# A change to a kernel

A Trainium2 kernel in Tile. Each change is traced through the code before it is run; then its result is given, and at the end why.

## The inputs

From the reference program:

~~~python
D_MODEL = 1024
BATCH = 1
SEQ = 256
DEPTH = 2
D_RNN = 1024
RNN_BLOCKS = 16
RNN_BLOCK = D_RNN // RNN_BLOCKS
CONV_A = 4
LRU_C = 8.0
HEAD_DIM = 64
ATTN_GROUPS = ((128, 1), (512, 4), (2048, 16))
N_GROUPS = len(ATTN_GROUPS)
HEADS_PER_GROUP = 4
N_ATTN_HEADS = N_GROUPS * HEADS_PER_GROUP
D_ATTN = N_ATTN_HEADS * HEAD_DIM
D_ATTN_OUT = HEADS_PER_GROUP * HEAD_DIM
ROT_DIM = HEAD_DIM // 4
ROPE_THETA = 500000.0
Q_BLOCK = 128
RWKV_HEAD = 64
D_RWKV = 1024
N_RWKV_HEADS = D_RWKV // RWKV_HEAD
DECAY_LORA = 64
AAA_LORA = 64
GATE_LORA = 128
MV_LORA = 32
RWKV_GN_EPS = 64e-5
N_SHIFT = 3 * D_RWKV + DECAY_LORA + AAA_LORA + GATE_LORA
N_BRANCH = 3
IN_SPLITS = (D_RNN, D_RNN, D_ATTN, D_ATTN, D_ATTN, N_SHIFT, N_BRANCH * D_MODEL)
N_IN = sum(IN_SPLITS)
RWKV_SPLITS = (D_RWKV, D_RWKV, D_RWKV, DECAY_LORA, AAA_LORA, GATE_LORA)
D_FF = 2816
CONV_F = 3
ALPHA = (2 * DEPTH) ** 0.25
BETA = (8 * DEPTH) ** -0.25
LN_EPS = 1e-5
~~~

The reference program's inputs, by name, type and shape:

~~~text
x: float32 [1, 256, 1024]
c: float32 [1, 1024]
positions: int32 [1, 256]
mod_w: float32 [2, 1024, 6144]
mod_b: float32 [2, 6144]
w_in: float32 [2, 1024, 10752]
w_in_vres: float32 [1, 1024, 32]
conv_a_w: float32 [2, 4, 1024]
conv_a_b: float32 [2, 1024]
lru_wa: float32 [2, 16, 64, 64]
lru_ba: float32 [2, 1024]
lru_wx: float32 [2, 16, 64, 64]
lru_bx: float32 [2, 1024]
lru_lambda: float32 [2, 1024]
rwkv_mu: float32 [2, 3328]
mu_vres: float32 [1, 32]
w0: float32 [2, 1024]
w2: float32 [2, 64, 1024]
a0: float32 [2, 1024]
a2: float32 [2, 64, 1024]
g2: float32 [2, 128, 1024]
v0: float32 [1, 1024]
v2: float32 [1, 32, 1024]
k_k: float32 [2, 1024]
k_a: float32 [2, 1024]
r_k: float32 [2, 16, 64]
ln_x_w: float32 [2, 1024]
ln_x_b: float32 [2, 1024]
proj_a: float32 [2, 1024, 1024]
proj_b: float32 [2, 256, 1024]
proj_c: float32 [2, 1024, 1024]
w_o: float32 [2, 1024, 1024]
ln1_w: float32 [2, 1024]
ln1_b: float32 [2, 1024]
ffn_up: float32 [2, 1024, 5632]
ffn_conv_w: float32 [2, 3, 5632]
ffn_conv_b: float32 [2, 5632]
ffn_down: float32 [2, 2816, 1024]
ln2_w: float32 [2, 1024]
ln2_b: float32 [2, 1024]
~~~

## The kernel

This version passes the check below. Parts that the changes do not touch are left out, as marked.

~~~python
import math
from contextlib import ExitStack
import numpy as np
import concourse.bass as bass
import concourse.tile as tile
from concourse import mybir
from concourse._compat import with_exitstack
import concourse._compat as _compat
def _quiet(msg, *args, **kwargs):
    pass
_compat.warn_once_per_call_stack = _quiet
_compat.log.warn_once_per_call_stack = _quiet
try:
    bass.log.warn_once_per_call_stack = _quiet
except Exception:
    pass
F32 = mybir.dt.float32
F32R = mybir.dt.float32r
I32 = mybir.dt.int32
AF = mybir.ActivationFunctionType
OP = mybir.AluOpType
AX = mybir.AxisListType
PSUM = bass.MemoryType.PSUM
DRAM = bass.MemoryType.DRAM
S = 256
D = 1024
L = 2
NFF = 22
ALPHA = (2 * L) ** 0.25
KAPPA = math.exp(-0.5)
NEG = -1e30
_PCOLS = [("conv_w", 32), ("conv_b", 8), ("ba", 8), ("bx", 8), ("lam", 8), ("mu", 26), ("w0", 8), ("a0", 8),
          ("k_k", 8), ("k_a", 8), ("r_k", 8), ("lnx_w", 8), ("lnx_b", 8), ("ln1_w", 8), ("ln1_b", 8),
          ("fw", 132), ("fb", 44), ("ln2_w", 8), ("ln2_b", 8), ("mod_b", 48), ("v0", 8), ("mu_v", 1)]
_POFF = {}
# ... lines 36 to 39 left out
NPC = _n
DEBUG = None
WB = 3
TRACE = None
NW = 4
NS2 = 54
NT1 = 16
_TABLES = {AF.Exp: ("exp", "lnexp"), AF.Ln: ("lnexp",), AF.Tanh: ("exp", "gelu", "silu"), AF.Sqrt: ("sqrt",),
           AF.Silu: ("silu",), AF.Gelu_apprx_tanh: ("gelu",), AF.Sin: ("silu",)}
class Flow:
    LAT = 0.2
    SLACK = 3.0
    class Stream:
        def __init__(self, name, gen, prio):
            self.name, self.gen, self.prio = name, gen, prio
            self.dep = self.end = 0.0
            self.wait = None
    def __init__(self):
        self.t = {"PE": 0.0, "ACT": 0.0, "DVE": 0.0, "POOL": 0.0}
        self.done, self.side, self.dense = {}, [], None
        self.cur = self.Stream("", None, 0)
        self.tables = None
    def charge(self, eng, us):
        c = self.cur
        self.t[eng] = max(self.t[eng], c.dep) + us
        c.end = max(c.end, self.t[eng])
    def table(self, func):
        need = _TABLES.get(func)
        if need is not None and self.tables not in need:
            self.tables = need[0]
            self.t["ACT"] += 1.3
    def sync(self, us=0.0):
        self.cur.dep = max(self.cur.dep, self.cur.end + self.LAT + us)
    def mark(self, *key):
        self.done[key] = self.cur.end
    def spawn(self, name, gen, prio):
        s = self.Stream(name, gen, prio)
        s.dep = s.end = self.cur.end
        self.side.append(s)
        self.side.sort(key=lambda z: z.prio)
    def ready(self, s):
        if s.wait is not None:
            if s.wait not in self.done:
                return None
            s.dep = max(s.dep, self.done[s.wait] + self.LAT)
            s.wait = None
        return s.dep
    def step(self, s):
# ... lines 88 to 94 left out
        except StopIteration:
            self.mark(*s.name)
            if s is self.dense:
                self.dense = None
            else:
                self.side.remove(s)
        self.cur = old
    def run(self, gen):
        self.dense = self.Stream(("dense",), gen, 9)
        while self.dense is not None or self.side:
# ... lines 105 to 107 left out
            for s in self.side:
# ... lines 109 to 113 left out
                deps.append((max(d, now), s))
            else:
                s = self.dense
                d = self.ready(s) if s is not None else None
                if d is None or d > now:
                    if d is not None:
# ... lines 120 to 123 left out
class Eng:
    def __init__(self, eng, key, flow):
        self.eng, self.key, self.flow = eng, key, flow
    def __getattr__(self, name):
        f = getattr(self.eng, name)
        def call(*a, **k):
            r = f(*a, **k)
            if TRACE is not None:
                TRACE.append((r.ins.name, self.key))
            o = a[0] if a else k["out"]
            n = 1
            for d in o.shape[1:]:
# ... lines 136 to 143 left out
            elif self.key == "DVE":
                us = 0.08 + 1.04e-3 * n
            else:
                us = 0.1 + 2e-3 * n
            self.flow.charge(self.key, us)
# ... lines 149 to 153 left out
def hybrid_kernel(ctx: ExitStack, tc: tile.TileContext, x, c, positions, mod_w, w_in, w_qkv, w_vres, lru, lora, g2w,
                  v2w, params, w_pa, w_pb, w_pc, w_o, w_up, w_dn, out):
    nc = tc.nc
    fl = Flow()
    V, SC, G, T = Eng(nc.vector, "DVE", fl), Eng(nc.scalar, "ACT", fl), Eng(nc.gpsimd, "POOL", fl), Eng(nc.tensor, "PE", fl)
    const = ctx.enter_context(tc.tile_pool(name="const", bufs=1))
    sb = ctx.enter_context(tc.tile_pool(name="sb", bufs=1))
    wp = ctx.enter_context(tc.tile_pool(name="wp", bufs=3))
    pm = ctx.enter_context(tc.tile_pool(name="pm", bufs=3, space=PSUM))
    px = ctx.enter_context(tc.tile_pool(name="px", bufs=3, space=PSUM))
    dram = ctx.enter_context(tc.tile_pool(name="dram", bufs=2, space=DRAM))
    ctx.enter_context(tc.manual_schedule())
    def mmt():
        return pm.tile([128, 512], F32, name="mm")
    def aux():
        return px.tile([128, 512], F32, name="aux")
    def faux():
        return px.tile([128, 512], F32, name="faux", bufs=2)
    def s2(shape, name, dtype=F32):
        return sb.tile(shape, dtype, name=name, tag="s2", bufs=NS2)
    def t1(shape, name, dtype=F32):
        return sb.tile(shape, dtype, name=name, tag="t1", bufs=NT1)
    def preload():
        nc.scalar.preload_act_table_set("natural_log_exp_and_others")
        fl.table(AF.Ln)
    def flat(t):
        return t.rearrange("p a t -> p (a t)")
    def rows(p):
        return slice(64 * p, 64 * p + 64)
    def c4(t):
        return t.rearrange("p (c t) -> p c t", c=4)
    def par(l, name, i, n=1, rows=128):
        o = _POFF[name] + i
        return P[l][:rows, o:o + n]
    def xs(X, t):
        return X[t // 2][:, t % 2]
    def load_x(src):
        X = [s2([128, 2, S], f"X{i}") for i in range(4)]
        for i in range(4):
            nc.sync.dma_start(X[i], src[:, 2 * i:2 * i + 2])
        return X
    pending, flying = [], []
    wlist, wstate = [], {"dma": 0, "prep": 0, "take": 0, "used": 0}
    wtiles, wready = {}, {}
    def w_dma():
        i = wstate["dma"]
        src, n = wlist[i]
        w = wp.tile([128, 1024], F32, name="w32", bufs=NW)
        nc.sync.dma_start(w[:, :n], src)
        wtiles[i] = w
        wstate["dma"] += 1
    def w_prep():
# ... lines 206 to 211 left out
        hi = wp.tile([128, 1024], F32R, name="whi", bufs=WB)
        lo = wp.tile([128, 1024], F32R, name="wlo", bufs=WB)
# ... lines 214 to 219 left out
    def w_load():
        while wstate["dma"] < min(wstate["prep"] + NW - (len(flying) or bool(pending)), len(wlist)):
            w_dma()
    def more():
        w_load()
        while wstate["prep"] < min(wstate["used"] + WB, len(wlist)):
            if wstate["prep"] == wstate["dma"]:
                w_load()
            w_prep()
    def take():
        more()
        i = wstate["take"]
        wstate["take"] += 1
        fl.cur.dep = wready.pop(i)
        return wtiles.pop(i)
    def used():
        wstate["used"] += 1
    s_bc = const.tile([128, D], F32, name="s_bc")
    nc.sync.dma_start(s_bc, bass.AP(tensor=c.tensor, offset=c.offset, ap=[[0, 128], [1, D]]))
    P = []
    for l in range(L):
        p = const.tile([128, NPC], F32, name=f"par{l}")
        nc.gpsimd.dma_start(p, params[l])
        P.append(p)
    pos = const.tile([128, 2], I32, name="pos")
    nc.gpsimd.dma_start(pos, positions)
    modv = [const.tile([128, 48], F32, name=f"modv{l}") for l in range(L)]
    zero = const.tile([128, 1], F32, name="zero")
# ... lines 248 to 250 left out
    for l in range(L):
        b = const.tile([128, 48], F32, name=f"modb{l}")
# ... lines 253 to 257 left out
    def mod_dma(l, n):
        w = wp.tile([128, 1024], F32, name="w32", bufs=NW)
        nc.sync.dma_start(w, mod_w[l, n])
        return w
    def mod_dot(l, n, w):
        V.tensor_tensor_reduce(w, w, s_bc, 0.5 if n // 8 == 2 else 1.0, modb[l][:, n:n + 1], OP.mult, OP.add,
                               modv[l][:, n:n + 1])
    def tick():
        if flying:
            mod_dot(*flying.pop(0))
        if pending and wstate["dma"] - wstate["prep"] + len(flying) < NW:
            k = pending.pop(0)
            flying.append((*k, mod_dma(*k)))
    def new_h():
        return (sb.tile([128, 8, S], F32R, name="hh"), sb.tile([128, 8, S], F32R, name="hl"))
    def split(hi, lo, src):
        SC.activation(hi, src, AF.Copy)
        fl.sync()
        V.tensor_tensor(lo, src, hi.bitcast(F32), OP.subtract)
    def split_h(hh, hl, t, src, sc, bi):
        h = t1([128, S], "h32")
        G.tensor_scalar(h, src, sc, bi, OP.mult, OP.add)
        SC.activation(hh[:, t], src, AF.Identity, scale=sc, bias=bi)
        fl.sync()
        V.tensor_tensor(hl[:, t], h, hh[:, t].bitcast(F32), OP.subtract)
    H = {}
    def start():
        X = None
        order = [n for t in range(8) for n in (t, 8 + t)]
        ws = [mod_dma(0, n) for n in order[:2]]
        X = load_x(x)
        ws += [mod_dma(0, n) for n in order[2:4]]
        H[0, 0] = new_h()
        for i, n in enumerate(order):
            mod_dot(0, n, ws.pop(0))
            if i + 4 < 16:
                ws.append(mod_dma(0, order[i + 4]))
            else:
                w_dma()
            if n >= 8:
                t = n - 8
                split_h(*H[0, 0], t, xs(X, t), modv[0][:, n:n + 1], modv[0][:, t:t + 1])
    K = {}
    def consts_a():
        ident = const.tile([128, 128], F32, name="ident")
# ... lines 303 to 305 left out
        maskA = const.tile([128, 128], F32, name="maskA")
# ... lines 307 to 313 left out
        ones_d = const.tile([128, 128], F32, name="ones_d")
        V.memset(ones_d, 1.0 / D)
        blk1 = const.tile([128, 128], F32, name="blk1")
        blkm = const.tile([128, 128], F32, name="blkm")
        blkc = const.tile([128, 128], F32, name="blkc")
# ... lines 319 to 323 left out
        epsc = const.tile([128, 3], F32, name="epsc")
# ... lines 325 to 327 left out
        mb0 = const.tile([128, 1], F32, name="mb0")
# ... lines 329 to 331 left out
        pi = const.tile([128, 1], I32, name="pi")
        G.iota(pi, pattern=[[0, 1]], base=0, channel_multiplier=1)
        V.tensor_scalar(pi, pi, 3, None, OP.bitwise_and)
        pf = const.tile([128, 1], F32, name="pf")
# ... lines 336 to 338 left out
        eye4 = const.tile([128, 8, 32], F32, name="eye4")
# ... lines 340 to 342 left out
        for l in range(L):
            o = const.tile([128, 27], F32, name=f"omu{l}")
# ... lines 345 to 347 left out
            for nm in ("w0", "a0", "v0", "ba", "bx", "k_a"):
                o = const.tile([128, 8], F32, name=f"h_{nm}{l}")
                V.tensor_scalar(o, par(l, nm, 0, 8), 0.5, None, OP.mult)
                K[nm, l] = o
            o = const.tile([128, 8], F32, name=f"omka{l}")
            V.tensor_scalar(o, K["k_a", l], -1.0, 1.0, OP.mult, OP.add)
            K["omka", l] = o
    def consts_b():
        am = [const.tile([128, 3, 128], F32, name=f"am{i}") for i in range(2)]
# ... lines 357 to 374 left out
        posf = const.tile([128, 2], F32, name="posf")
        V.tensor_copy(posf, pos)
        invf = const.tile([128, 8], F32, name="invf")
# ... lines 378 to 381 left out
        ang = const.tile([128, 2, 8], F32, name="ang")
# ... lines 383 to 385 left out
        TWO_PI = 2 * math.pi
# ... lines 387 to 389 left out
        for name, shift in (("cos", 0.25), ("sin", 0.0)):
            n = const.tile([128, 2, 8], F32, name="n" + name)
            r = const.tile([128, 2, 8], F32, name="t" + name)
# ... lines 393 to 400 left out
            PI = 3.1415925
# ... lines 402 to 407 left out
        for l in range(L):
            lam = par(l, "lam", 0, 8)
            t = const.tile([128, 6, 8], F32, name=f"sp{l}")
# ... lines 411 to 432 left out
            yield
    jobs = []
    def job(srcs, body, pre=None, mod=None):
        wlist.extend(srcs)
        jobs.append((body, pre, mod))
    def dense():
        for body, pre, mod in jobs:
            if pre is not None:
                pre()
            yield from body()
            if mod is not None:
                if mod != "":
                    pending.append(mod)
                tick()
    def mm3(ps, W, act, koff, k0, nk, n0, width, first, last, need=None):
        hi, lo = W
        for k in range(nk):
            if need is not None and (*need, k) not in fl.done:
                yield (*need, k)
            ah, al = act(k0 + k)
            o = (koff + k) * width + n0
            wh, wl = hi[:, o:o + 128], lo[:, o:o + 128]
            T.matmul(ps, wh, ah, start=first and k == 0, stop=False)
            T.matmul(ps, wh, al, start=False, stop=False)
            T.matmul(ps, wl, ah, start=False, stop=last and k == nk - 1)
            yield
    def after_pe():
        fl.cur.dep = fl.cur.end = fl.t["PE"]
    def feat(src, act, post, pre=None, need=None, mod=None, hneed=None):
        def body():
            for z in need or ():
                if z not in fl.done:
                    yield z
            W = take()
            ps = mmt()[:, :S]
            yield from mm3(ps, W, act, 0, 0, 8, 0, 128, True, True, hneed)
            used()
            after_pe()
            post(ps)
        job([(src, 1024)], body, pre, mod)
    def pairs(ls):
        return lambda k: (ls()[k // 2][0][:, k % 2], ls()[k // 2][1][:, k % 2])
    v_first = dram.tile([4, 128, 2, S], F32, name="v_first", bufs=1)
    Xs = {}
    def layer(l):
        E = {}
        def act1(k):
            hh, hl = H[l, 0]
            return hh[:, k], hl[:, k]
        def act2(k):
            hh, hl = H[l, 1]
            return hh[:, k], hl[:, k]
        def shifted(dst, ps, mu_ap, om_ap, rows=128):
            SC.activation(dst, ps[:rows], AF.Identity, scale=om_ap)
            fl.sync()
            V.scalar_tensor_tensor(dst[:, 1:], ps[:rows, :S - 1], mu_ap, dst[:, 1:], OP.mult, OP.add)
        def loras():
            def post_l(ps):
                zl = sb.tile([128, S], F32, name="zl")
                shifted(zl, ps, par(l, "mu", 24), K["omu", l][:, 24:25])
                fl.sync()
                SC.activation(zl[0:64], zl[0:64], AF.Tanh)
                E["zl"] = zl
                fl.mark("zl", l)
            def post_g(ps):
                zg = sb.tile([128, S], F32, name="zg")
                shifted(zg, ps, par(l, "mu", 25), K["omu", l][:, 25:26])
                fl.sync()
                SC.activation(zg, zg, AF.Tanh, scale=0.5)
                fl.sync()
                V.tensor_scalar(zg, zg, 0.5, 0.5, OP.mult, OP.add)
                E["zg"] = zg
# ... lines 505 to 507 left out
            if l:
                def body():
                    hi, lo = take()
                    ps = mmt()[0:32, :S]
                    for k in range(8):
                        ah, al = act1(k)
                        wh, wl = hi[:, 32 * k:32 * k + 32], lo[:, 32 * k:32 * k + 32]
                        T.matmul(ps, wh, ah, start=k == 0, stop=False)
                        T.matmul(ps, wh, al, start=False, stop=False)
                        T.matmul(ps, wl, ah, start=False, stop=k == 7)
                        yield
                    used()
                    after_pe()
                    zv = sb.tile([32, S], F32, name="zv")
                    shifted(zv, ps, par(l, "mu_v", 0, rows=32), K["omu", l][:32, 26:27], rows=32)
                    E["zv"] = zv
                    fl.mark("zv", l)
                job([(w_vres, 256)], body)
        def zc(qt, need=None):
            for off, nm_ in ((8, "k"), (0, "r"), (16, "v")):
                for k in range(2):
                    i = off + 2 * qt + k
                    def post(ps, i=i, k=k, nm_=nm_):
                        if k == 0:
                            E[nm_, qt] = s2([128, 2, S], nm_)
                        shifted(E[nm_, qt][:, k], ps, par(l, "mu", i), K["omu", l][:, i:i + 1])
                        fl.mark(nm_, l, qt, k)
                        if l == 0 and nm_ == "v" and k == 1:
                            nc.gpsimd.dma_start(v_first[qt], E["v", qt])
                    feat(w_in[l, 16 + i], act1, post, need=need)
        def branch_c(qt):
            ident, blk1, epsc = K["ident"], K["blk1"], K["epsc"]
# ... lines 540 to 551 left out
            for w_ in range(2):
# ... lines 553 to 557 left out
                for j in range(2):
                    T0 = 2 * qt + j
                    if w_ == 0:
                        SC.activation(cum[:, j, :, 1:], c4(ps[:, S * j:S * j + S]), AF.Tanh, scale=0.5,
                                      bias=K["w0", l][:, T0:T0 + 1])
                    else:
                        SC.activation(a_[:, j], ps[:, S * j:S * j + S], AF.Tanh, scale=0.5, bias=K["a0", l][:, T0:T0 + 1])
                yield
# ... lines 566 to 588 left out
            ce = sb.tile([128, 2, 4], F32, name="ce", bufs=4)
            V.tensor_copy(ce, cum[:, :, :, 64])
            BK = [s2([128, 4, 2, 64], f"BK{j}") for j in range(2)]
            KR = [s2([128, 4, 2, 64], f"KR{j}") for j in range(2)]
# ... lines 593 to 627 left out
            UV = [s2([128, 4, 2, 64], f"UV{p}") for p in range(2)]
# ... lines 629 to 649 left out
            AL = [s2([128, 4, 2, 64], f"AL{p}") for p in range(2)]
            AR = [s2([128, 4, 2, 64], f"AR{p}") for p in range(2)]
# ... lines 652 to 666 left out
            D1 = dram.tile([4, 8, 32, 32], F32, name="D1")
# ... lines 668 to 677 left out
            KB = [s2([128, 2, 4, 64], f"KB{p}") for p in range(2)]
# ... lines 679 to 690 left out
            NP = sb.tile([128, 32, 32], F32, name="NP", bufs=1)
# ... lines 692 to 695 left out
            VS = t1([128, 8, 32], "VS")
# ... lines 697 to 718 left out
            XT = s2([128, 8, 64], "XT")
# ... lines 720 to 744 left out
            Y = s2([128, 2, S], "Y")
            Sp = None
            def bank():
                return aux().rearrange("p (j i) -> p j i", j=8)[:, :2]
            for c_ in range(4):
# ... lines 750 to 757 left out
                R = t1([128, 2, 64], "R")
# ... lines 759 to 769 left out
                if c_ < 3:
# ... lines 771 to 775 left out
                    if c_:
                        V.tensor_tensor(Sn, Sp, ce[:, :, c_:c_ + 1].to_broadcast([128, 2, 64]), OP.mult)
                        fl.sync()
                        V.tensor_tensor(Sn, Sn, ps, OP.add)
                    else:
                        fl.sync()
                        V.tensor_copy(Sn, ps)
# ... lines 783 to 820 left out
        def qkv():
            for j in range(9):
                kind, g = divmod(j, 3)
                def body(j=j, kind=kind):
                    ps = mmt()
                    Ws = [take(), take()]
                    hh, hl = H[l, 0]
                    for tk in range(2):
                        po = ps[:, S * tk:S * tk + S]
                        for kk in range(8):
                            (hi, lo), k = Ws[kk // 4], kk % 4
                            wh, wl = hi[:, 256 * k:256 * k + 256], lo[:, 256 * k:256 * k + 256]
                            ah, al = hh[:, kk, 128 * tk:128 * tk + 128], hl[:, kk, 128 * tk:128 * tk + 128]
                            T.matmul(po, ah, wh, start=kk == 0, stop=False)
                            T.matmul(po, ah, wl, start=False, stop=False)
                            T.matmul(po, al, wh, start=False, stop=kk == 7)
                            yield
                            if tk and k == 3:
                                used()
                                more()
                    after_pe()
                    t = s2([128, 2, 4, 64], ("q", "k", "v")[kind] + "t")
                    SC.activation(t.rearrange("p a h d -> p (a h d)"), ps, AF.Copy, scale=0.125 if kind == 0 else 1.0)
                    E["qkv", j] = t
                    fl.mark("qkv", l, j)
                job([(w_qkv[l, 2 * j], 1024), (w_qkv[l, 2 * j + 1], 1024)], body)
        def rotary():
            yield ("consts",)
            for j in range(6):
# ... lines 850 to 854 left out
                rt = sb.tile([128, 4, 2, 4, 8], F32, name="rt", bufs=1)
# ... lines 856 to 866 left out
                fl.sync()
                tr = s2([128, 2, 2, 128], "qT" if j < 3 else "kT")
                SC.activation(tr, pt, AF.Copy)
                E["T", j] = tr
            yield ("qkv", l, 8)
            E["yb"] = s2([128, 2, 4, 64], "yb")
            E["den"] = sb.tile([128, 2, 4, 4], F32, name="den")
# ... lines 874 to 888 left out
        def attn(a):
            den, yb = E["den"], E["yb"]
            for h in (2 * a, 2 * a + 1):
                r0 = 64 * (h % 2)
                for tt_ in range(2):
                    keys = [0] if tt_ == 0 else [0, 1]
                    scs = []
                    nm = sb.tile([128, 3], F32, name="nm", bufs=4)
                    for i, sk in enumerate(keys):
# ... lines 898 to 903 left out
                        V.tensor_tensor_reduce(sc.rearrange("p g s -> p (g s)"), ps[:, :384],
                                               K["am"][0 if sk == tt_ else 1].rearrange("p g s -> p (g s)"), 1.0, NEG,
                                               OP.add, OP.max, nm[:, i:i + 1])
                        scs.append(sc)
                        yield
                    if len(keys) == 2:
                        V.tensor_tensor(nm[:, 0:1], nm[:, 0:1], nm[:, 1:2], OP.max)
                    V.tensor_scalar(nm[:, 2:3], nm[:, 0:1], -1.0, None, OP.mult)
# ... lines 912 to 917 left out
                    for i, sk in enumerate(keys):
# ... lines 919 to 924 left out
                        if i == 0:
                            if len(keys) == 2:
                                V.tensor_tensor(den[:, tt_, h, 0:1], den[:, tt_, h, 0:1], den[:, tt_, h, 1:2], OP.add)
                            V.reciprocal(den[:, tt_, h, 2:3], den[:, tt_, h, 0:1])
                        yield
                    n = 0
                    for i, sk in enumerate(keys):
                        for g in range(3):
                            T.matmul(pt[:, 384:448], pTs[i][:, g], E["qkv", 6 + g][:, sk, h], start=n == 0,
                                     stop=n == 3 * len(keys) - 1)
                            n += 1
                    fl.sync()
                    V.tensor_scalar(yb[:, tt_, h], pt[:, 384:448], den[:, tt_, h, 2:3], None, OP.mult)
                    yield
        def lru_in(hf):
            for k in range(4):
                j = 4 * hf + k
                def post(ps, j=j, k=k):
                    if k % 2 == 0:
                        E["xc", hf, k // 2] = s2([128, 2, S], "xc")
                    x_ = E["xc", hf, k // 2][:, k % 2]
                    SC.activation(x_, ps, AF.Identity, scale=par(l, "conv_w", j), bias=par(l, "conv_b", j))
                    fl.sync()
                    for d in range(1, 4):
                        V.scalar_tensor_tensor(x_[:, d:], ps[:, :S - d], par(l, "conv_w", 8 * d + j), x_[:, d:],
                                               OP.mult, OP.add)
                    fl.mark("xa", l, hf, k)
                feat(w_in[l, j], act1, post, need=[("B", l)] if k == 0 and hf == 0 else None)
            for k in range(4):
                def post(ps, k=k):
                    if k % 2 == 0:
                        E["ge", hf, k // 2] = s2([128, 2, S], "ge")
                    SC.activation(E["ge", hf, k // 2][:, k % 2], ps, AF.Gelu_apprx_tanh)
                    fl.mark("ga", l, hf, k)
                feat(w_in[l, 8 + 4 * hf + k], act1, post)
# ... lines 960 to 962 left out
            w = [s2([128, 2, 2, 128], "wg") for _ in range(2)]
            for q in range(2):
                G.memset(w[q], 0.0)
                for k in range(2):
                    for p in range(2):
                        nc.sync.dma_start(w[q][64 * p:64 * p + 64, :, k, 64 * p:64 * p + 64],
                                          lru[l, k, p, :, 4 * hf + 2 * q:4 * hf + 2 * q + 2])
            def pair(name):
                return [s2([128, 2, S], name) for _ in range(2)]
            cc, z = K["sp", l]
            rr, ii, tt = pair("rr"), pair("ii"), pair("tt")
            for k in range(4):
                yield ("xa", l, hf, k)
                j = 4 * hf + k
                q, e = k // 2, k % 2
                xc = E["xc", hf, q]
                pr = faux()
                T.matmul(pr[:, :S], w[q][:, e, 0], xc[:, e], start=True, stop=True)
                T.matmul(pr[:, S:], w[q][:, e, 1], xc[:, e], start=True, stop=True)
                fl.sync()
                SC.activation(rr[q][:, e], pr[:, :S], AF.Tanh, scale=0.5, bias=K["ba", l][:, j:j + 1])
                SC.activation(ii[q][:, e], pr[:, S:], AF.Tanh, scale=0.5, bias=K["bx", l][:, j:j + 1])
                SC.activation(tt[q][:, e], rr[q][:, e], AF.Tanh, scale=z[:, j:j + 1], bias=z[:, j:j + 1])
                yield
                V.scalar_tensor_tensor(ii[q][:, e], ii[q][:, e], 1.0, xc[:, e], OP.add, OP.mult)
            for k in range(4):
                j = 4 * hf + k
                SC.activation(rr[k // 2][:, k % 2], rr[k // 2][:, k % 2], AF.Exp, scale=cc[:, j:j + 1], bias=cc[:, j:j + 1])
            yield
            for q in range(2):
                a2 = s2([128, 2, S], "a2")
                SC.activation(a2, rr[q], AF.Square)
                fl.sync()
                V.scalar_tensor_tensor(tt[q], a2, 1.0, tt[q], OP.add, OP.mult)
                yield
            for q in range(2):
                SC.activation(tt[q], tt[q], AF.Sqrt, scale=0.25)
            yield
            for q in range(2):
                xc = E["xc", hf, q]
                V.tensor_tensor(ii[q], ii[q], tt[q], OP.mult)
                for e in range(2):
                    V.tensor_tensor_scan(xc[:, e], rr[q][:, e], ii[q][:, e], 0.0, OP.mult, OP.add)
                yield
            for q in range(2):
                yield ("ga", l, hf, 2 * q + 1)
                ge, xc = E["ge", hf, q], E["xc", hf, q]
                V.tensor_tensor(ge, ge, xc, OP.mult)
                yield
                yah, yal = s2([128, 2, S], "yah", F32R), s2([128, 2, S], "yal", F32R)
                split(yah, yal, ge)
                E.setdefault("yA", []).append((yah, yal))
                yield
        def branch_a_all():
            for hf in range(2):
                yield from branch_a(hf)
        first, last = 1, 2
        E["mhl"] = []
        def gate_job(br, n, mod):
            def post(ps):
                gs = t1([128, S], "gs")
                SC.activation(gs, ps, AF.Tanh, scale=0.5)
                E["gs", br, n] = gs
            feat(w_in[l, 42 + 8 * br + n], act1, post, mod=mod)
        def merge_add(br, n, pp):
            gs = E.pop(("gs", br, n))
            if br == first and n % 2 == 0:
                E["mg", n // 2] = s2([128, 2, S], "mg")
            g = E["mg", n // 2][:, n % 2]
            if br == first:
                V.scalar_tensor_tensor(g, gs, 1.0, pp, OP.add, OP.mult)
                return
            V.scalar_tensor_tensor(gs, gs, 1.0, pp, OP.add, OP.mult)
            def rest():
                V.tensor_tensor(g, g, gs, OP.add)
                yield
                if br == last:
                    if n % 2 == 0:
                        E["mhl"].append((s2([128, 2, S], "mh", F32R), s2([128, 2, S], "ml", F32R)))
                    mh, ml = E["mhl"][n // 2]
                    split(mh[:, n % 2], ml[:, n % 2], g)
                    fl.mark("m", l, n)
            fl.spawn(("mrg", l, br, n), rest(), 0)
        def proj_job(br, n, wd, need, mod):
            ls = {0: lambda: E["yA"], 2: lambda: E["ycs"]}[br]
            feat(wd[l, n], pairs(ls), lambda ps: merge_add(br, n, ps), need=need, mod=mod)
        def pb_job(i, mod):
            def body():
                if ("B", l) not in fl.done:
                    yield ("B", l)
                W = take()
                for n in range(4 * i, 4 * i + 4):
                    ps = mmt()[:, :S]
                    yield from mm3(ps, W, pairs(lambda: E["yB"]), 0, 0, 2, 128 * (n % 4), 512, True, True)
                    if n % 4 == 3:
                        used()
                    after_pe()
                    merge_add(1, n, ps)
            job([(w_pb[l, i], 1024)], body, mod=mod)
        def yc_split():
            E["ycs"] = []
            for n in range(4):
                yield ("C", l, n)
                E["ycs"].append((s2([128, 2, S], "ych", F32R), s2([128, 2, S], "ycl", F32R)))
                split(*E["ycs"][-1], E["yc", n])
                yield
        class Stats:
            def __init__(self):
                self.sm = t1([128, S], "lsum")
                self.sq = t1([128, S], "lsq")
                self.ps = aux()
        def residual(key, t, ps, gt):
            if t == 0:
                E["st", key] = Stats()
            st, X = E["st", key], Xs[l]
            xt = xs(X, t)
            V.scalar_tensor_tensor(xt, ps, modv[l][:, gt * 8 + t:gt * 8 + t + 1], xt, OP.mult, OP.add)
            def rest():
                ones_d = K["ones_d"]
                if t == 0:
                    SC.activation(st.sq, xt, AF.Square)
                    return
                q = t1([128, S], "sqt")
                SC.activation(q, xt, AF.Square)
                if t < 7:
                    V.tensor_tensor(st.sm, xs(X, 0) if t == 1 else st.sm, xt, OP.add)
                    yield
                    V.tensor_tensor(st.sq, st.sq, q, OP.add)
                else:
                    T.matmul(st.ps[:, :S], ones_d, st.sm, start=True, stop=False)
                    T.matmul(st.ps[:, :S], ones_d, xt, start=False, stop=True)
                    T.matmul(st.ps[:, S:], ones_d, st.sq, start=True, stop=False)
                    T.matmul(st.ps[:, S:], ones_d, q, start=False, stop=True)
            fl.spawn(("res", key, l, t), rest(), 0)
        def norm_cols(wn, bn, nl, sh, sc):
            t = const.tile([128, 4, 8], F32, name=f"nc{l}{wn}")
            w, b = par(l, wn, 0, 8), par(l, bn, 0, 8)
            m = modv[nl]
            V.tensor_tensor(t[:, 0], w, m[:, 8 * sc:8 * sc + 8], OP.mult)
            V.tensor_tensor(t[:, 1], b, m[:, 8 * sc:8 * sc + 8], OP.mult)
            V.tensor_tensor(t[:, 1], t[:, 1], m[:, 8 * sh:8 * sh + 8], OP.add)
            V.tensor_scalar(t[:, 2], w, ALPHA, None, OP.mult)
            V.tensor_scalar(t[:, 3], b, ALPHA, None, OP.mult)
            return t
        def layer_norm(key, wn, bn, nxt, sh=0, sc=0):
            cols = norm_cols(wn, bn, nxt[0], sh, sc) if nxt else None
            yield ("res", key, l, 0)
            preload()
            yield ("res", key, l, 7)
            st, X = E["st", key], Xs[l]
            m2 = t1([128, S], "m2")
            SC.activation(m2, st.ps[:, :S], AF.Square)
            rs = t1([128, S], "rs")
            V.tensor_tensor(xs(X, 0), xs(X, 0), st.ps[:, :S], OP.subtract)
            fl.sync()
            V.tensor_tensor(rs, st.ps[:, S:], m2, OP.subtract)
            fl.sync()
            SC.activation(rs, rs, AF.Ln, bias=K["epsc"][:, 0:1])
            SC.activation(rs, rs, AF.Exp, scale=-0.5)
            for t in range(1, 4):
                V.tensor_tensor(xs(X, t), xs(X, t), st.ps[:, :S], OP.subtract)
            yield
            if nxt:
                H[nxt] = new_h()
            for t in range(8):
                xt = xs(X, t)
                V.tensor_tensor(xt, xt, rs, OP.mult)
                if t + 4 < 8:
                    V.tensor_tensor(xs(X, t + 4), xs(X, t + 4), st.ps[:, :S], OP.subtract)
                if nxt:
                    split_h(*H[nxt], t, xt, cols[:, 0, t:t + 1], cols[:, 1, t:t + 1])
                    fl.mark("h", *nxt, t)
                else:
                    SC.activation(xt, xt, AF.Identity, scale=par(l, wn, t), bias=par(l, bn, t))
                    nc.sync.dma_start(out[:, t], xt)
                yield
            if nxt:
                for t in range(8):
                    xt = xs(X, t)
                    SC.activation(xt, xt, AF.Identity, scale=cols[:, 2, t:t + 1], bias=cols[:, 3, t:t + 1])
                    yield
                if key == 1:
                    Xs["xd"] = xd = dram.tile([128, 8, S], F32, name="xd", bufs=1)
                    for i in range(4):
                        nc.gpsimd.dma_start(xd[:, 2 * i:2 * i + 2], X[i])
        def out_proj():
            def pre():
                Xs[l] = load_x(x if l == 0 else Xs["xd"])
            def scale():
                if l == 0:
                    for t in range(8):
                        SC.activation(xs(Xs[l], t), xs(Xs[l], t), AF.Copy, scale=ALPHA)
                        yield
            for n in range(8):
                def pre_n(n=n):
                    if n == 0:
                        fl.spawn(("xscale", l), scale(), 3)
                    if n == 6:
                        fl.spawn(("ln", l, 0), layer_norm(0, "ln1_w", "ln1_b", (l, 1), 3, 4), 1)
                feat(w_o[l, n], pairs(lambda: E["mhl"]), lambda ps, n=n: residual(0, n, ps, 2), pre=pre_n,
                     need=[("m", l, 7)])
            return pre
        def ffn():
            acts = []
            def up(ps, j, e):
                i = 2 * j + e
                u = t1([128, S], f"u{e}")
                E["u", e] = u
                SC.activation(u, ps, AF.Identity, scale=par(l, "fw", i), bias=par(l, "fb", i))
                fl.sync()
                for d in range(1, 3):
                    V.scalar_tensor_tensor(u[:, d:], ps[:, :S - d], par(l, "fw", 44 * d + i), u[:, d:], OP.mult, OP.add)
                if e == 0:
                    return
                u0 = E["u", 0]
                def rest():
                    SC.activation(u0, u0, AF.Silu)
                    yield
                    V.tensor_tensor(u0, u0, u, OP.mult)
                    yield
                    if j % 2 == 0:
                        acts.append((s2([128, 2, S], "fah", F32R), s2([128, 2, S], "fal", F32R)))
                    split(acts[j // 2][0][:, j % 2], acts[j // 2][1][:, j % 2], u0)
                fl.spawn(("up", l, j), rest(), 0)
            def group():
                Ws, pss = [], []
                for e in range(2):
                    Ws.append(take())
                    pss.append(mmt()[:, :S])
                gens = [mm3(pss[e], Ws[e], act2, 0, 0, 8, 0, 128, True, True, ("h", l, 1)) for e in range(2)]
                live = list(gens)
                while live:
                    for g in list(live):
                        try:
                            r = next(g)
                            while r is not None:
                                yield r
                                r = next(g)
                            yield
                        except StopIteration:
                            live.remove(g)
                used()
                used()
                after_pe()
                for e in range(2):
                    up(pss[e], 0, e)
            job([(w_up[l, 0], 1024), (w_up[l, 1], 1024)], group)
            for j in range(1, NFF):
                for e in range(2):
                    feat(w_up[l, 2 * j + e], act2, lambda ps, j=j, e=e: up(ps, j, e))
            for n in range(8):
                def body(n=n):
                    if n == 0:
                        yield ("up", l, NFF - 1)
                        if l + 1 < L:
                            pending.extend((l + 1, i) for i in range(16))
                    if n == 6:
                        if l + 1 < L:
                            fl.spawn(("ln", l, 1), layer_norm(1, "ln2_w", "ln2_b", (l + 1, 0), 0, 1), 1)
                        else:
                            fl.spawn(("ln", l, 1), layer_norm(1, "ln2_w", "ln2_b", None), 1)
                    ps = mmt()[:, :S]
                    k0 = 0
                    for nk in (8, 8, 6):
                        W = take()
                        yield from mm3(ps, W, pairs(lambda: acts), 0, k0, nk, 0, 128, k0 == 0, k0 + nk == NFF)
                        k0 += nk
                        used()
                        tick()
                    after_pe()
                    residual(1, n, ps, 5)
                job([(w_dn[l, n, :, 0:1024], 1024), (w_dn[l, n, :, 1024:2048], 1024), (w_dn[l, n, :, 2048:2816], 768)], body)
        def spawn_c(qt):
            fl.spawn(("C", l, qt), branch_c(qt), 1)
        def spawn_b():
            fl.spawn(("B", l), rotary(), 2)
        def spawn_a():
            fl.spawn(("A", l), branch_a_all(), 3)
        n0 = len(jobs)
        loras()
        zc(0)
        zc(1)
        n1 = len(jobs)
        qkv()
        zc(2)
        zc(3)
        n2 = len(jobs)
        lru_in(0)
        lru_in(1)
        cols = [(l, n) for n in range(16, 48)]
        for i in range(2):
            for n in range(4 * i, 4 * i + 4):
                gate_job(1, n, cols.pop(0))
            pb_job(i, None)
        for n in range(8):
            gate_job(0, n, cols.pop(0))
            proj_job(0, n, w_pa, [("A", l)], cols.pop(0))
        n3 = len(jobs)
        def m0_done():
            fl.mark("m0", l)
            fl.spawn(("ycs", l), yc_split(), 1)
        gate_job(2, 0, cols.pop(0))
        for n in range(8):
            if n < 7:
                gate_job(2, n + 1, cols.pop(0))
            proj_job(2, n, w_pc, [("ycs", l)], "")
        n4 = len(jobs)
        load = out_proj()
        for qt in range(4):
            hook(n0, lambda qt=qt: spawn_c(qt))
        hook(n1, spawn_b)
        hook(n2 - 6, spawn_a)
        hook(n3, m0_done)
        hook(n4 - 3, load)
        ffn()
    def hook(i, f):
        body, pre, mod = jobs[i]
        def both():
            if pre is not None:
                pre()
            f()
        jobs[i] = (body, both, mod)
    for l in range(L):
        layer(l)
    fl.cur.end = 0.0
    start()
    consts_a()
    for t in range(8):
        fl.done["h", 0, 0, t] = 0.0
    fl.t = dict.fromkeys(fl.t, 0.0)
    fl.spawn(("consts",), consts_b(), 2)
    fl.run(dense())
def _feat(w):
    l, k, n = w.shape
    return w.reshape(l, k // 128, 128, n // 128, 128).transpose(0, 3, 2, 1, 4).reshape(l, n // 128, 128, k)
def _cols(v):
    return v.reshape(-1, 128).T
def _arrays(x, c, positions, mod_w, mod_b, w_in, w_in_vres, conv_a_w, conv_a_b, lru_wa, lru_ba, lru_wx, lru_bx,
            lru_lambda, rwkv_mu, mu_vres, w0, w2, a0, a2, g2, v0, v2, k_k, k_a, r_k, ln_x_w, ln_x_b, proj_a, proj_b,
            proj_c, w_o, ln1_w, ln1_b, ffn_up, ffn_conv_w, ffn_conv_b, ffn_down, ln2_w, ln2_b):
    o = {}
    o["x"] = x[0].T.reshape(8, 128, S).transpose(1, 0, 2)
    o["c"] = c
    o["positions"] = positions.reshape(2, 128).T
    o["mod_w"] = mod_w.transpose(0, 2, 1).reshape(L, 48, 128, D)
    o["w_in"] = _feat(np.concatenate([w_in[:, :, :2048], w_in[:, :, 4352:]], axis=2))
    q = w_in[:, :, 2048:4352].reshape(L, 2, 4, 128, 9, 256)
    o["w_qkv"] = q.transpose(0, 4, 1, 3, 2, 5).reshape(L, 18, 128, 1024)
    o["w_vres"] = w_in_vres[0].reshape(8, 128, 32).transpose(1, 0, 2).reshape(128, 256)
    lr = np.stack([lru_wa, lru_wx], axis=1).reshape(L, 2, 8, 2, 64, 64)
    o["lru"] = lr.transpose(0, 1, 3, 4, 2, 5)
    o["lora"] = np.concatenate([w2, a2], axis=1)
    o["g2w"] = g2
    o["v2w"] = v2[0]
    perm = np.arange(44).reshape(2, 22).T.reshape(-1)
    rows = []
    for l in range(L):
        mv = np.zeros((128, 1), np.float32)
        mv[:32, 0] = mu_vres[0]
        d = {"conv_w": _cols(conv_a_w[l]), "conv_b": _cols(conv_a_b[l]), "ba": _cols(lru_ba[l]), "bx": _cols(lru_bx[l]),
             "lam": _cols(lru_lambda[l]), "mu": _cols(rwkv_mu[l]), "w0": _cols(w0[l]), "a0": _cols(a0[l]),
             "k_k": _cols(k_k[l]), "k_a": _cols(k_a[l]), "r_k": _cols(r_k[l]), "lnx_w": _cols(ln_x_w[l]),
             "lnx_b": _cols(ln_x_b[l]), "ln1_w": _cols(ln1_w[l]), "ln1_b": _cols(ln1_b[l]),
             "fw": np.concatenate([_cols(ffn_conv_w[l, j])[:, perm] for j in range(3)], axis=1),
             "fb": _cols(ffn_conv_b[l])[:, perm], "ln2_w": _cols(ln2_w[l]), "ln2_b": _cols(ln2_b[l]),
             "mod_b": _cols(mod_b[l]), "v0": _cols(v0[0]), "mu_v": mv}
        rows.append(np.concatenate([d[k] for k, _ in _PCOLS], axis=1))
    o["params"] = np.stack(rows)
    o["w_pa"] = _feat(proj_a)
    o["w_pb"] = proj_b.reshape(L, 2, 128, 2, 512).transpose(0, 3, 2, 1, 4).reshape(L, 2, 128, 1024)
    o["w_pc"] = _feat(proj_c)
    o["w_o"] = _feat(w_o)
    o["w_up"] = _feat(ffn_up)[:, perm]
    o["w_dn"] = _feat(ffn_down)
    return {k: np.ascontiguousarray(v) for k, v in o.items()}
_ORDER = ["x", "c", "positions", "mod_w", "w_in", "w_qkv", "w_vres", "lru", "lora", "g2w", "v2w", "params", "w_pa",
          "w_pb", "w_pc", "w_o", "w_up", "w_dn"]
def kernel(**inputs):
    import concourse.bacc as _bacc
    from concourse.bass_utils import run_bass_kernel_spmd as _run
    host = _arrays(**{k: np.asarray(v) for k, v in inputs.items()})
    nc = _bacc.Bacc("TRN2", target_bir_lowering=False, num_devices=1)
    arrays, args = {}, []
    for name in _ORDER:
        a = host[name]
        arrays[f"in_{name}_dram"] = a
        args.append(nc.dram_tensor(f"in_{name}_dram", a.shape, mybir.dt.from_np(a.dtype), kind="ExternalInput").ap())
    args.append(nc.dram_tensor("out_0_dram", (128, 8, S), F32, kind="ExternalOutput").ap())
    with tile.TileContext(nc) as tc:
        hybrid_kernel(tc, *args)
    r = _run(nc, [arrays], core_ids=[0])
    got = r.results[0]["out_0_dram"]
    return np.ascontiguousarray(got.transpose(1, 0, 2).reshape(D, S).T)[None]
~~~

## The check

Each version is built for the chip and then run in the instruction-level simulator with its race detector on. The run must end, and the outputs must be finite and agree with the reference within bounds. A version can fail by a data race, a semaphore race, a deadlock, NaN or inf, wrong values, a read of memory that it has not written, or a refusal by the build. The simulator fills memory that was never written with NaN and refuses most reads of bytes that still belong to an earlier tile. Tile gives a tile its slot at its first write; tiles of one tag take their slots in the order in which the code first writes them, while other ready work may be reordered; a deadlock over slots is found when the kernel is built.

## Change 1, to the kernel above

~~~diff
--- before.py
+++ after.py
@@ -1214,8 +1214,6 @@
                 def body(n=n):
                     if n == 0:
                         yield ("up", l, NFF - 1)
-                        if l + 1 < L:
-                            pending.extend((l + 1, i) for i in range(16))
                     if n == 6:
                         if l + 1 < L:
                             fl.spawn(("ln", l, 1), layer_norm(1, "ln2_w", "ln2_b", (l + 1, 0), 0, 1), 1)
@@ -1228,7 +1226,6 @@
                         yield from mm3(ps, W, pairs(lambda: acts), 0, k0, nk, 0, 128, k0 == 0, k0 + nk == NFF)
                         k0 += nk
                         used()
-                        tick()
                     after_pe()
                     residual(1, n, ps, 5)
                 job([(w_dn[l, n, :, 0:1024], 1024), (w_dn[l, n, :, 1024:2048], 1024), (w_dn[l, n, :, 2048:2816], 768)], body)
@@ -1249,24 +1246,30 @@
         n2 = len(jobs)
         lru_in(0)
         lru_in(1)
-        cols = [(l, n) for n in range(16, 48)]
         for i in range(2):
             for n in range(4 * i, 4 * i + 4):
-                gate_job(1, n, cols.pop(0))
+                gate_job(1, n, None)
             pb_job(i, None)
         for n in range(8):
-            gate_job(0, n, cols.pop(0))
-            proj_job(0, n, w_pa, [("A", l)], cols.pop(0))
+            gate_job(0, n, None)
+            proj_job(0, n, w_pa, [("A", l)], None)
         n3 = len(jobs)
         def m0_done():
             fl.mark("m0", l)
             fl.spawn(("ycs", l), yc_split(), 1)
-        gate_job(2, 0, cols.pop(0))
+        gate_job(2, 0, None)
         for n in range(8):
             if n < 7:
-                gate_job(2, n + 1, cols.pop(0))
-            proj_job(2, n, w_pc, [("ycs", l)], "")
+                gate_job(2, n + 1, None)
+            proj_job(2, n, w_pc, [("ycs", l)], None)
         n4 = len(jobs)
+        cols = [(l, n) for n in range(16, 48)]
+        if l + 1 < L:
+            cols += [(l + 1, n) for n in range(16)]
+        for i in range(n1, n4):
+            body, pre, _ = jobs[i]
+            k, e = divmod((i + 1 - n1) * len(cols), n4 - n1)
+            jobs[i] = (body, pre, cols[k - 1] if e < len(cols) else "")
         load = out_proj()
         for qt in range(4):
             hook(n0, lambda qt=qt: spawn_c(qt))
~~~

### Trace

1. Two of the diff's three hunks.
 - FFN down `body`, n == 0: the `pending.extend` of columns (l+1, 0..15) goes.
 - Job list: `gate_job`, `proj_job` and `pb_job` now all get mod `None`. A loop then rewrites the mod field of jobs n1..n4-1 with a column or `""`. The list `cols` holds (l,16..47), plus (l+1,0..15) when l = 0.

2. How many jobs lie in n1..n4? `qkv()` gives 9, `zc(2)` and `zc(3)` give 12, and `lru_in` twice gives 16. Branch 1 gives 8 gates and 2 `pb_job`. Branch 0 gives 16 and branch 2 gives 16. The total is 79. `len(cols)` is 48 for l = 0 and 32 for l = 1.

3. Does the `divmod` give each column once? For l = 0:
 - i = n1 gives 48 = 0*79+48. Here e = 48 is not below 48, so the mod is `""`.
 - i = n1+1 gives 96, k = 1, e = 17, so the mod is cols[0].
 - A middle trip, i+1-n1 = 40, gives 1920 = 24*79+24, so cols[23].
 - The last trip gives 79*48, k = 48, e = 0, so cols[47] = (1,15).

 The product grows by 48 < 79 per trip, so k rises by at most one, and e < 48 exactly when it rises. No column is skipped or doubled, and k-1 is never -1 because k = 0 occurs only with e = 48. For l = 1 the last trip likewise gives cols[31] = (1,47). The index arithmetic closes.

4. Do the later hooks lose the new mod? `hook` unpacks `body, pre, mod = jobs[i]` and stores mod back. It runs after the loop, and the loop keeps `pre`. The deferred `body` closures are unchanged. This closes.

5. Can `tick` in the qkv and zc jobs overfill w32? `w_load` stops at `prep + NW - (len(flying) or bool(pending))`, which is prep+3 while a column is pending or in flight. `tick` issues only if `dma - prep + len(flying) < NW`. With dma-prep = 3 and flying empty it issues, giving 4 tiles for NW = 4. A difference of 4 merely postpones the column. Counts stay within the tag. The body of `w_prep` is partly left out, so its release point rests on the counters.

6. Is every column dotted before its reader? `tick` has two stages:
 - `if flying: mod_dot(*flying.pop(0))`
 - then `k = pending.pop(0)` and `flying.append((*k, mod_dma(*k)))`.

 A column appended at one job is therefore loaded at that job's tick at the earliest, and `modv` is written only at a later tick. Column cols[0] of layer 0, appended at n1+1, is dotted at n1+2. That is far before its reader in `residual(0, ...)`.

7. What about the last column? Job n4-1 is `proj_job(2, 7, ...)`, now with mod (0's list) (1,15). `dense` appends it and calls `tick()`. That tick dots the previous flying column, if any, and at best starts the DMA for (1,15). Afterwards `flying` or `pending` still holds it. The next tick must come from a job with mod not None, or from an explicit call.

8. Which jobs follow? `out_proj` calls `feat(...)` with no mod. The FFN up jobs and `group` have none either. The down jobs are built by `job([...], body)` with mod None, and their explicit `tick()` was removed. Layer 1 starts with `loras`, `zc(0)` and `zc(1)`, whose printed `feat` and `job` calls pass no mod; the lora job lines 505 to 507 are left out. The next printed tick is at layer 1's n1, long after layer 0's down projection in job order.

9. Who reads (1,15) before that? At the down body with n == 6, layer 0 spawns `layer_norm(1, "ln2_w", "ln2_b", (l + 1, 0), 0, 1)`. Its first line calls `norm_cols` with nl = 1, sh = 0, sc = 1. There `V.tensor_tensor(t[:, 0], w, m[:, 8 * sc:8 * sc + 8], OP.mult)` reads `modv[1][:, 8:16]`, including column 15. H[1,0] is produced through this stream, and layer 1's act1 products wait for or read it. The read cannot slip behind the layer 1 tick, since `jobs` is consumed in order and layer 1's products depend on that H. The old code ran 24 down ticks here. Its 16 columns were loaded and dotted by about trip 17, and the n == 6 spawn comes after 18 ticks.

10. Has column 15 of `modv[1]` any other writer? `modv` is made by `const.tile([128, 48], ...)`. The only printed writer is `mod_dot`, one column at a time. `start()` dots only layer 0, columns 0..15. Lines 248 to 250 and 253 to 257 are left out; no printed line fills `modv`. On the printed lines, 4 bytes per partition are read unwritten. The simulator holds NaN there. The value read there feeds `cols[:, 0, 7]`, then hh and hl tile 7, then every layer 1 contraction.

11. Does layer 1 have the same fault? (1,47) is loaded at its last mid-layer job, and no tick follows in the whole program. `residual(1, 7, ps, 5)` reads column 5*8+7 = 47, which no dot ever writes. This is a second, independent instance, met later.

12. Could the stranded w32 tile hang the build instead? The (1,15) tile is held from n4-1 until layer 1's n1, across 8 + 44 + 24 weight tiles of layer 0. With `len(flying)` = 1 the loads keep to three tiles beyond prep, and slots come from a free pool, so three slots keep turning over. A strict ring would stall, but no printed line shows one. The hang stays possible, not established.

13. Do PSUM or the other tags change? No new matmul or PSUM tile appears. The early writes to `modv[1]` columns 0..14 land in a const tile with no other user at that time, and Tile tracks the accesses. This closes.

14. Weighing. The pipeline in `tick` needs one further tick to flush, and both deliberate slots for it are gone: the trailing `""` mods and the down-loop ticks. The first fault met is the read of `modv[1][:, 15]` in layer 0's second `norm_cols`, on every schedule, before anything writes it. If a left-out line initialised `modv`, the result would be wrong values; a slot deadlock is a smaller possibility. The forecast is a read of memory never written.

Verdict before the run: it reads memory that it has not written, or goes out of bounds (chance of passing: 3 in 100).

### Result

The version read memory that it had not written, or went out of bounds.

~~~text
RuntimeError: Attempt to read data for sbuf tensor modv1_83 (id: 11) accessed memory that's partially uninitialized
~~~

## Trying a fix

Step 9 found this: `modv1_83` is `modv[1]`, partially unwritten because (1,15), assigned at job n4-1, gets no later tick before `norm_cols`. Step 11's (1,47) is the same slip. The spread must end earlier, leaving trailing `""` ticks in both layers; this loop serves both.

~~~diff
--- before.py
+++ after.py
@@ -1269,6 +1269,6 @@
         for i in range(n1, n4):
             body, pre, _ = jobs[i]
-            k, e = divmod((i + 1 - n1) * len(cols), n4 - n1)
-            jobs[i] = (body, pre, cols[k - 1] if e < len(cols) else "")
+            k, e = divmod((i + 1 - n1) * len(cols), n4 - 2 - n1)
+            jobs[i] = (body, pre, cols[k - 1] if e < len(cols) and k <= len(cols) else "")
         load = out_proj()
         for qt in range(4):
~~~

With divisor 77 the last column falls on job n4-3. Job n4-2 gives remainder 48 or 32, hence `""`; job n4-1 gives k = 49 for layer 0, stopped by the new bound, and remainder 64 for layer 1. Each `take` leaves at most three weight tiles ahead if `w_prep` advances by one, so the column loads at once and one tick remains spare. Shifted ticks could disturb the build's slot order, a small risk. Chance of passing: 88 in 100.

The patched version passed the check.

The run confirms that the dots come before their readers in the simulator; a chip was not tried. The patch cures the fault and gives up only spreading columns over the last two jobs; the down loop's `tick()` was another place. "Each `take` leaves at most three" is too wide: a qkv job's second can leave four, back to three by its tick, granted the forecast's guess at `w_prep`'s left-out lines.

## Why change 1 failed

The deciding rule, that unwritten bytes may as a rule not be read, is the check's. Before the change, the down ticks wrote layer 1's first 16 columns, and two `""` jobs followed layer l's column 47. The code settles the harm on a chip (not run): the read takes whatever lies in column 15 instead of the modulation value.

The trace in hindsight. The forecast was right. Steps 7 to 9 decided it. Recounts agree: 9 + 12 + 16 + 10 + 16 + 16 = 79 jobs, and 6 * 3 = 18 old down ticks before the n == 6 spawn, against the 17 needed. The result closes step 12's doubt, since the build finished, and step 10's, since no left-out line filled all of `modv[1]`. Step 8 rested partly on the left-out lora job lines, step 10 on the left-out setup lines. Step 11's second fault was never reached by a run of the failing version; in the patched version layer 1's column 47 is submitted at n4-3 too, with two ticks after it.

To carry over. When work fed through a two-stage `tick()` is rescheduled, check for every item, the last one above all, that a further tick follows the tick that starts its load and precedes its first reader, for each layer separately. The job that submits an item may not load it at once, since `tick()` postpones the load while the tiles are full.
